# A change to a kernel

A Trainium2 kernel in Tile for eight cores. Each change is traced through the code before it is run; then its result is given, and at the end why.

## The inputs

From the reference program:

~~~python
D_MODEL = 1024
BATCH = 1
SEQ = 512
DEPTH = 1
N_META = 16
BLOCK_Q = 128
RMS_EPS = 1e-6
MLA_HEADS = 16
MLA_Q_RANK = 256
MLA_KV_RANK = 128
MLA_NOPE_DIM = 64
MLA_ROPE_DIM = 32
MLA_V_DIM = 64
MLA_WIDTH = MLA_HEADS * MLA_V_DIM
MLA_SCALE = 1.0 / math.sqrt(MLA_NOPE_DIM + MLA_ROPE_DIM)
ROPE_THETA = 10000.0
FOX_HEADS = 16
FOX_HEAD_DIM = 64
FOX_WIDTH = FOX_HEADS * FOX_HEAD_DIM
FOX_SCALE = 1.0 / math.sqrt(FOX_HEAD_DIM)
IN_SPLITS = (MLA_Q_RANK, MLA_KV_RANK, MLA_ROPE_DIM, MLA_WIDTH,
             FOX_WIDTH, FOX_WIDTH, FOX_WIDTH, FOX_HEADS, FOX_WIDTH,
             D_MODEL, D_MODEL)
IN_WIDTH = sum(IN_SPLITS)
kernel_name = 'hybrid_mla_fox_gated_merge'
_drawn_inputs = setup_float32
def setup_float32(seed: int = 0) -> dict:
    key = jax.random.key(0)
    ks = jax.random.split(key, 13)
    f32 = jnp.float32
    def gain(k, n):
        return 1.0 + 0.1 * jax.random.normal(k, (DEPTH, n), f32)
    def dense(k, fan_in, fan_out):
        return jax.random.normal(k, (DEPTH, fan_in, fan_out), f32) * fan_in ** -0.5
    return {
        'x': jax.random.normal(ks[0], (BATCH, SEQ, D_MODEL), f32),
        'meta_tokens': jax.random.normal(ks[1], (N_META, D_MODEL), f32),
        'pre_norm_g': gain(ks[2], D_MODEL),
        'w_in': dense(ks[3], D_MODEL, IN_WIDTH),
        'fox_forget_b': jax.random.uniform(ks[4], (DEPTH, FOX_HEADS), f32, 1.0, 4.0),
        'mla_q_norm_g': gain(ks[5], MLA_Q_RANK),
        'mla_kv_norm_g': gain(ks[6], MLA_KV_RANK),
        'w_uq': dense(ks[7], MLA_Q_RANK, MLA_HEADS * (MLA_NOPE_DIM + MLA_ROPE_DIM)),
        'w_ukv': dense(ks[8], MLA_KV_RANK, MLA_HEADS * (MLA_NOPE_DIM + MLA_V_DIM)),
        'w_br_mla': dense(ks[9], MLA_WIDTH, D_MODEL),
        'w_br_fox': dense(ks[10], FOX_WIDTH, D_MODEL),
        'w_out': dense(ks[11], D_MODEL, D_MODEL),
        'post_norm_g': gain(ks[12], D_MODEL),
    }
def setup_float32(seed=0):
    import zlib
    import numpy as np
    out = dict(_drawn_inputs(seed))
    spreads = {}
    factors = {}
    for name, (base, spread) in spreads.items():
        noise = np.random.default_rng([zlib.crc32(name.encode()), seed]).standard_normal(out[name].shape)
        drawn = base * np.exp(spread * noise) if base else spread * noise
        out[name] = __import__('jax').numpy.asarray(drawn.astype(out[name].dtype))
    for name, factor in factors.items():
        out[name] = (out[name] * factor).astype(out[name].dtype)
    return out
def setup_inputs():
    return {k: jnp.asarray(v).astype(jnp.bfloat16) for k, v in setup_float32(0).items()}
~~~

## The kernel

This version passes the check below.

~~~python
import math
import ml_dtypes
import numpy as np
from concourse import bass, bass_isa, mybir
BF = mybir.dt.bfloat16
F32 = mybir.dt.float32
ACT = mybir.ActivationFunctionType
ALU = mybir.AluOpType
AX = mybir.AxisListType
D = 1024
NM = 16
S = 512
L = S + NM
EPS = 1e-6
MLA_SCALE = 1.0 / math.sqrt(96.0)
FOX_SCALE = 0.125
O_LAT, O_ZM, O_FQ, O_FK, O_FV, O_F, O_ZF, O_G = 0, 416, 1440, 2464, 3488, 4512, 4528, 5552
G8 = [list(range(8))]
SHARD = ("core_a", "core_b", "hbm")
def input_shard_spec():
    return {
        "w_uq": (None, None, SHARD),
        "w_ukv": (None, None, SHARD),
        "fox_forget_b": (None, SHARD),
    }
ONES2 = float(np.array([1.0, 1.0], ml_dtypes.bfloat16).view(np.float32)[0])
def _rope_tables():
    half = 16
    inv = 10000.0 ** (-np.arange(half, dtype=np.float64) / half)
    ang = np.arange(L, dtype=np.float64)[:, None] * inv[None, :]
    c, s = np.cos(ang), np.sin(ang)
    ktab = np.concatenate([c, c, -s, s], axis=1).astype(np.float32)
    cq = np.concatenate([c.T, c.T], 0)[:, NM:]
    sq = np.concatenate([-s.T, s.T], 0)[:, NM:]
    qtab = np.concatenate([cq, sq], 0).astype(ml_dtypes.bfloat16)
    return ktab, qtab
def kernel(tc, ins, outs):
    nc = tc.nc
    PE, DVE, SC, GP, SP = nc.tensor, nc.vector, nc.scalar, nc.gpsimd, nc.sync
    out = outs[0]
    x, meta, w_in = ins["x"], ins["meta_tokens"], ins["w_in"]
    ktab_np, qtab_np = _rope_tables()
    ktab_d = nc.inline_tensor(ktab_np, name="ktab_c")
    qtab_d = nc.inline_tensor(qtab_np, name="qtab_c")
    with tc.block(schedule_with_timeline_sim=True):
        with (
            tc.sbuf_pool(name="sb", bufs=1) as sb,
            tc.sbuf_pool(name="wk", bufs=2) as wk,
            tc.psum_pool(name="ps", bufs=2) as ps,
        ):
            def T(shape, dt, name):
                return sb.tile(shape, dt, name=name)
            def pbf(name, tag):
                return ps.tile([128, 1024], BF, name=name, tag=tag, bufs=2)
            def pf(name, tag):
                return ps.tile([128, 512], F32, name=name, tag=tag, bufs=2)
            def behind(ins, other):
                tc.add_manual_dep(ins.ins, other.ins.name,
                                  mybir.DependencyInfo(mybir.DependencyClass.NoSync, mybir.DependencyReason.DATA),
                                  reason="issue order")
            def after(ins, other):
                tc.add_manual_dep(ins.ins, other.ins.name,
                                  mybir.DependencyInfo(mybir.DependencyClass.Sync, mybir.DependencyReason.DATA),
                                  reason="load pacing")
            gl = T([11, 128], BF, "gl")
            SC.dma_start(out=gl[0:8, :], in_=ins["pre_norm_g"][0, :].rearrange("(k p) -> k p", p=128))
            SC.dma_start(out=gl[8:10, :], in_=ins["mla_q_norm_g"][0, :].rearrange("(k p) -> k p", p=128))
            SC.dma_start(out=gl[10:11, :], in_=ins["mla_kv_norm_g"][:, :])
            xb = [T([128, D], BF, f"xb{b}") for b in range(4)]
            xo = T([80, D], BF, "xo")
            for b in range(4):
                SP.dma_start(out=xb[b][:], in_=x[0, 128 * b:128 * (b + 1), :])
            SP.dma_start(out=xo[64:80, :], in_=meta[:, :])
            pid = SP.partition_id()
            w_v = w_in[0].rearrange("(k p) n -> p k n", p=128)
            def wload(name, off, n):
                t = T([128, 8, n], BF, name)
                return t, SP.dma_start(out=t[:], in_=w_v[:, :, bass.ds(pid * n + off, n)])
            wfv = T([128, 8, 130], BF, "wfv")
            SP.dma_start(out=wfv[:, :, 0:128], in_=w_v[:, :, bass.ds(pid * 128 + O_FV, 128)])
            SP.dma_start(out=wfv[:, :, 128:130], in_=w_v[:, :, bass.ds(pid * 2 + O_F, 2)])
            fb = T([128, 2], BF, "fb")
            SP.dma_start(out=fb[:], in_=ins["fox_forget_b"][0:1, :].broadcast_to([128, 2]))
            SP.dma_start(out=xo[0:64, :], in_=x[0, bass.ds(pid * 64, 64), :])
            wlat = T([128, 8, 416], BF, "wlat")
            for h in range(2):
                SP.dma_start(out=wlat[:, 4 * h:4 * h + 4, :], in_=w_v[:, 4 * h:4 * h + 4, 0:416])
            ktab = T([80, 64], F32, "ktab")
            SP.dma_start(out=ktab[64:80, :], in_=ktab_d[0:NM, :])
            SP.dma_start(out=ktab[0:64, :], in_=ktab_d[bass.ds(pid * 64 + NM, 64), :])
            wfk, _ = wload("wfk", O_FK, 128)
            wfq, _ = wload("wfq", O_FQ, 128)
            wz = T([128, 8, 256], BF, "wz")
            SP.dma_start(out=wz[:, :, 128:256], in_=w_v[:, :, bass.ds(pid * 128 + O_ZF, 128)])
            SP.dma_start(out=wz[:, :, 0:128], in_=w_v[:, :, bass.ds(pid * 128 + O_ZM, 128)])
            wuq_r = T([128, 2, 192], BF, "wuq_r")
            SP.dma_start(out=wuq_r[:], in_=ins["w_uq"][0].rearrange("(k p) n -> p k n", p=128))
            wukv = T([128, 2, 128], BF, "wukv")
            for w in range(2):
                SP.dma_start(out=wukv[:, w, :].rearrange("p (h c) -> p h c", h=2),
                             in_=ins["w_ukv"][0].rearrange("p (h w c) -> p h w c", h=2, w=2)[:, :, w, :])
            qtab = T([128, 2, S], BF, "qtab")
            for h in range(2):
                SP.dma_start(out=qtab[64 - 64 * h:128 - 64 * h, h, :], in_=qtab_d[:, :])
            wg, _ = wload("wg", O_G, 256)
            held = []
            wbr = {}
            for nm in ("w_br_fox", "w_br_mla", "w_out"):
                wbr[nm] = T([128, 8, D], BF, nm)
                v = ins[nm][0].rearrange("(k p) n -> p k n", p=128)
                for h in range(8):
                    held.append(SP.dma_start(out=wbr[nm][:, h, :], in_=v[:, h, :]))
            wout = wbr["w_out"]
            gbc = T([128, 256], BF, "gbc")
            xr = T([128, 2, 256], BF, "xr")
            for j in range(4):
                held.append(SP.dma_start(out=gbc[32 * j:32 * j + 32, :],
                            in_=ins["post_norm_g"][0:1, 256 * j:256 * j + 256].broadcast_to([32, 256])))
                held.append(SP.dma_start(out=xr[32 * j:32 * j + 32, :, :],
                                         in_=x[0, bass.ds(pid * 64, 64), 256 * j:256 * j + 256]
                                         .rearrange("(c t) f -> t c f", c=2)))
            for i in range(4, len(held)):
                after(held[i], held[i - 4])
            SC.preload_act_table_set("natural_log_exp_and_others")
            ident = T([128, 128], BF, "ident")
            DVE.memset(ident[:], 1.0)
            GP.affine_select(out=ident[:], in_=ident[:], pattern=[[1, 128]], compare_op=ALU.is_equal, fill=0.0,
                             base=0, channel_multiplier=-1)
            W = T([128, 384], F32, "W")
            DVE.memset(W[:], 1.0)
            GP.affine_select(out=W[:], in_=W[:], pattern=[[1, 384]], compare_op=ALU.is_equal, fill=0.0,
                             base=-128, channel_multiplier=-1)
            identf = W[:, 128:256]
            warm = T([128, 512], BF, "warm")
            DVE.memset(warm[:].bitcast(F32), ONES2)
            wp = pf("warm", "o")
            for _ in range(7):
                PE.matmul(wp[:], lhsT=warm[:, 0:128], rhs=warm[:], start=True, stop=True)
            tri = T([128, L], BF, "tri")
            DVE.memset(tri[:].bitcast(F32), ONES2)
            GP.affine_select(out=tri[:], in_=tri[:], pattern=[[1, L]], compare_op=ALU.is_ge, fill=0.0,
                             base=0, channel_multiplier=-1)
            quad = T([128, 4, 32], F32, "quad")
            DVE.tensor_reduce(out=quad[:, 0, :], in_=W[:, 128:256].rearrange("p (q j) -> p j q", q=4), axis=AX.X, op=ALU.add)
            DVE.tensor_copy(out=quad[:, 1:4, :], in_=quad[:, 0:1, :].to_broadcast([128, 3, 32]))
            epst = T([128, 1], F32, "epst")
            DVE.memset(epst[:], EPS)
            KF = [T([128, L], BF, f"KF{h}") for h in range(2)]
            QF = [T([128, S], BF, f"QF{h}") for h in range(2)]
            KM = [T([128, L], BF, f"KM{h}") for h in range(2)]
            QM = [T([128, S], BF, f"QM{h}") for h in range(2)]
            VF = T([128, 5, 2, 65], BF, "VF")
            VM = T([128, 5, 2, 65], BF, "VM")
            LF = T([128, 5, 65], BF, "LF")
            PT = {(br, h): T([128, 6 * S], BF, f"P{br}{h}") for br in "fm" for h in range(2)}
            P = {k: t[:, 0:5 * S].rearrange("p (k c) -> p k c", k=5) for k, t in PT.items()}
            own0 = [(0, 64), (64, 128)]
            aug = [(64, 128), (0, 64)]
            for h in range(2):
                a, b = aug[h]
                DVE.memset(KF[h][a:b, :].bitcast(F32), ONES2)
                DVE.memset(QF[h][a:b, :], 0.0)
            DVE.memset(VF[:, :, :, 64:65], 2.0)
            GP.memset(qtab[0:64, 0, :], 1.0)
            GP.memset(qtab[64:128, 1, :], 1.0)
            DVE.memset(VM[:, :, :, 64:65], 2.0)
            DVE.memset(LF[:], 0.0)
            ss = T([128, 4], F32, "ss")
            sso = T([80, 1], F32, "sso")
            sqa = T([128, D], BF, "sqa")
            sqd = T([128, D], BF, "sqd")
            def square(b, src, n, eng, dst):
                if eng == "A":
                    return SC.activation(out=sqa[0:n, :], in_=src[0:n, :], func=ACT.Square, accum_out=dst)
                return DVE.scalar_tensor_tensor(out=sqd[0:n, :], in0=src[0:n, :], scalar=1.0, in1=src[0:n, :],
                                                op0=ALU.mult, op1=ALU.mult, accum_out=dst)
            square(0, xb[0], 128, "A", ss[:, 0:1])
            square(2, xb[2], 128, "A", ss[:, 2:3])
            gT = T([128, 11], F32, "gT")
            gp = pbf("gp", "mm")
            PE.transpose(gp[:, 0:11], gl[:], ident[0:11, 0:11])
            gcp = DVE.tensor_copy(out=gT[:], in_=gp[:, 0:11])
            def power(name, src, n, c):
                t = T([128, c], F32, name + "l")
                SC.activation(out=t[0:n, :], in_=src, func=ACT.Ln)
                r = T([128, c], F32, name)
                last = SC.activation(out=r[0:n, :], in_=t[0:n, :], func=ACT.Exp, scale=-0.5)
                return r, last
            uT = T([128, 8, L], BF, "uT")
            uo = T([128, 8, 80], BF, "uo")
            firstD = lastD = None
            for pr in range(2):
                for hf in range(2):
                    tp = pbf(f"tp{pr}{hf}", "w" if pr == 0 else "s")
                    for kk in range(4):
                        k = 4 * hf + kk
                        for b in range(2):
                            PE.transpose(tp[:, 256 * kk + 128 * b:256 * kk + 128 * b + 128],
                                         xb[2 * pr + b][:, 128 * k:128 * k + 128], ident[:])
                    c0 = NM + 256 * pr
                    for kk in range(4):
                        k = 4 * hf + kk
                        if hf == 0:
                            lastD = DVE.tensor_scalar(out=uT[:, k, c0:c0 + 256], in0=tp[:, 256 * kk:256 * kk + 256],
                                              scalar1=gT[:, k:k + 1], scalar2=None, op0=ALU.mult)
                            if pr == 0:
                                firstD = lastD
                        else:
                            lastA = SC.activation(out=uT[:, k, c0:c0 + 256], in_=tp[:, 256 * kk:256 * kk + 256], func=ACT.Copy,
                                          scale=gT[:, k:k + 1])
            tp = pbf("tpo", "mm")
            for k in range(8):
                PE.transpose(tp[:, 80 * k:80 * k + 80], xo[0:80, 128 * k:128 * k + 128], ident[0:80, 0:80])
            DVE.tensor_tensor(out=uo[:], in0=tp[:, 0:640].rearrange("p (k t) -> p k t", k=8),
                              in1=gT[:, 0:8].unsqueeze(2).to_broadcast([128, 8, 80]), op=ALU.mult)
            GP.tensor_copy(out=uT[:, :, 0:NM], in_=uo[:, :, 64:80])
            behind(square(1, xb[1], 128, "D", ss[:, 1:2]), firstD)
            behind(square(3, xb[3], 128, "D", ss[:, 3:4]), lastD)
            behind(square(4, xo, 80, "A", sso[:]), lastA)
            mcol = T([128, 4], F32, "mcol")
            DVE.tensor_scalar(out=mcol[:], in0=ss[:], scalar1=1.0 / D, scalar2=EPS, op0=ALU.mult, op1=ALU.add)
            r6 = T([128, 6], F32, "r6")
            DVE.memset(r6[:], 0.0)
            lcol = T([128, 4], F32, "lcol")
            SC.activation(out=lcol[:], in_=mcol[:], func=ACT.Ln)
            SC.activation(out=r6[:, 1:5], in_=lcol[:], func=ACT.Exp, scale=-0.5)
            rcol = r6[:, 1:5]
            mown = T([80, 1], F32, "mown")
            DVE.tensor_scalar(out=mown[:], in0=sso[:], scalar1=1.0 / D, scalar2=EPS, op0=ALU.mult, op1=ALU.add)
            rown, _ = power("rown", mown[:], 80, 1)
            mo = T([80, 2], F32, "mo")
            meps = T([80, 1], F32, "meps")
            DVE.tensor_scalar(out=meps[:], in0=mown[:], scalar1=EPS, scalar2=None, op0=ALU.mult)
            R = T([128, L], F32, "R")
            rps0 = pf("rps0", "s")
            rps1 = pf("rps1", "s")
            PE.matmul(rps1[:, 0:NM], lhsT=rown[0:80, 0:1].to_broadcast([80, 128]), rhs=W[0:80, 192:208], start=True,
                      stop=True)
            PE.matmul(rps1[:, 64:69], lhsT=W[:, 112:240], rhs=r6[:, 1:6], start=True, stop=False)
            PE.matmul(rps1[:, 64:69], lhsT=W[:, 240:368], rhs=r6[:, 0:5], start=False, stop=False)
            rlast = PE.matmul(rps1[:, 64:65], lhsT=W[0:80, 192:320], rhs=rown[0:80, 0:1], start=False, stop=True)
            rp = T([128, 5], F32, "rp")
            DVE.tensor_copy(out=rp[:], in_=rps1[:, 64:69])
            DVE.tensor_copy(out=R[:, 0:NM], in_=rps1[:, 0:NM])
            rhalf = T([128, 4], F32, "rhalf")
            DVE.tensor_scalar(out=rhalf[:], in0=rcol[:], scalar1=0.5, scalar2=None, op0=ALU.mult)
            fl = T([128, 5, 2], F32, "fl")
            DVE.memset(fl[:, 4, :], 0.0)
            late = []
            for g in range(2):
                vps = pf(f"vps{g}", "mm")
                kts = (1, 2, 3) if g == 0 else (4, 0)
                for j, kt in enumerate(kts):
                    n = 128 if kt < 4 else 16
                    for k in range(8):
                        PE.matmul(vps[0:n, 130 * j:130 * j + 130], lhsT=uT[:, k, 128 * kt:128 * kt + n], rhs=wfv[:, k, :],
                                  start=k == 0, stop=k == 7)
                for j, kt in enumerate(kts):
                    n = 128 if kt < 4 else 16
                    DVE.scalar_tensor_tensor(out=fl[0:n, kt, :], in0=vps[0:n, 130 * j + 128:130 * j + 130],
                                             scalar=rp[0:n, kt:kt + 1], in1=fb[0:n, :], op0=ALU.mult, op1=ALU.add)
                for j, kt in enumerate(kts):
                    n = 128 if kt < 4 else 16
                    vv = vps[0:n, 130 * j:130 * j + 128].rearrange("p (h c) -> p h c", h=2)
                    vf = SC.activation(out=VF[0:n, kt, :, 0:64], in_=vv, func=ACT.Copy, scale=rp[0:n, kt:kt + 1])
                    if g == 1:
                        late.append(vf)
            flf = fl[:].rearrange("p a b -> p (a b)")
            ab = T([128, 10], F32, "ab")
            SC.activation(out=ab[:], in_=flf, func=ACT.Abs)
            SC.activation(out=ab[:], in_=ab[:], func=ACT.Exp, scale=-1.0)
            lfa = SC.activation(out=ab[:], in_=ab[:], func=ACT.Ln, bias=1.0)
            lf = T([128, 10], F32, "lf")
            DVE.scalar_tensor_tensor(out=lf[:], in0=flf, scalar=0.0, in1=ab[:], op0=ALU.min, op1=ALU.subtract)
            lfv = lf[:].rearrange("p (a b) -> p a b", b=2)
            lh = T([128, 5, 4], BF, "lh")
            DVE.tensor_copy(out=lh[:, :, 0:2], in_=lfv)
            lfl = DVE.tensor_tensor(out=lh[:, :, 2:4], in0=lfv, in1=lh[:, :, 0:2], op=ALU.subtract)
            DVE.tensor_copy(out=LF[:, :, 64:65], in_=lfv[:, :, 0:1])
            DVE.tensor_copy(out=LF[:, :, 0:1], in_=lfv[:, :, 1:2])
            lat = pf("lat", "o")
            for k in range(8):
                PE.matmul(lat[0:80, 0:416], lhsT=uo[:, k, :], rhs=wlat[:, k, :], start=k == 0, stop=k == 7)
            ln = T([80, 512], BF, "ln")
            lsq = wk.tile([128, 256], BF, name="lsq", tag="lsq", bufs=1)
            sq_ = T([80, 2], F32, "lss")
            SC.activation(out=lsq[0:80, :], in_=lat[0:80, 0:256], func=ACT.Square, accum_out=sq_[:, 0:1])
            SC.activation(out=lsq[0:80, 0:128], in_=lat[0:80, 256:384], func=ACT.Square, accum_out=sq_[:, 1:2])
            for j, n in ((0, 256), (1, 128)):
                DVE.scalar_tensor_tensor(out=mo[:, j:j + 1], in0=sq_[:, j:j + 1], scalar=1.0 / n, in1=meps[:],
                                         op0=ALU.mult, op1=ALU.add)
            ro, lro = power("ro", mo[:], 80, 2)
            kt1 = T([80, 32], F32, "kt1")
            kt2 = T([80, 32], F32, "kt2")
            DVE.scalar_tensor_tensor(out=kt1[:], in0=lat[0:80, 384:416], scalar=rown[0:80, :], in1=ktab[:, 0:32], op0=ALU.mult,
                                     op1=ALU.mult)
            DVE.scalar_tensor_tensor(out=kt2[:, 0:16], in0=lat[0:80, 400:416], scalar=rown[0:80, :], in1=ktab[:, 32:48], op0=ALU.mult,
                                     op1=ALU.mult)
            DVE.scalar_tensor_tensor(out=kt2[:, 16:32], in0=lat[0:80, 384:400], scalar=rown[0:80, :], in1=ktab[:, 48:64], op0=ALU.mult,
                                     op1=ALU.mult)
            DVE.tensor_tensor(out=ln[:, 384:512].rearrange("p (r c) -> p r c", r=4),
                              in0=kt1[:].unsqueeze(1).to_broadcast([80, 4, 32]),
                              in1=kt2[:].unsqueeze(1).to_broadcast([80, 4, 32]), op=ALU.add)
            DVE.tensor_scalar(out=ln[:, 0:256], in0=lat[0:80, 0:256], scalar1=ro[0:80, 0:1], scalar2=None, op0=ALU.mult)
            DVE.tensor_scalar(out=ln[:, 256:384], in0=lat[0:80, 256:384], scalar1=ro[0:80, 1:2], scalar2=None, op0=ALU.mult)
            kps = pf("kps", "w")
            kpm = pf("kpm", "o")
            for k in range(8):
                km = PE.matmul(kps[:], lhsT=wfk[:, k, :], rhs=uT[:, k, NM:L], start=k == 0, stop=k == 7)
                behind(km, rlast)
            for k in range(8):
                PE.matmul(kpm[:, 0:NM], lhsT=wfk[:, k, :], rhs=uT[:, k, 0:NM], start=k == 0, stop=k == 7)
            for b in range(4):
                PE.matmul(rps0[:, 128 * b:128 * b + 128], lhsT=r6[:, b + 1:b + 2].to_broadcast([128, 128]), rhs=identf,
                          start=True, stop=True)
            behind(SC.copy(out=R[:, NM:L], in_=rps0[:]), lfa)
            for vf in late:
                behind(vf, lfa)
            for h in range(2):
                a, b = own0[h]
                ke = DVE.tensor_tensor(out=KF[h][a:b, NM:L], in0=kps[a:b, :], in1=R[a:b, NM:L], op=ALU.mult)
                behind(ke, lfl)
                ke = DVE.tensor_tensor(out=KF[h][a:b, 0:NM], in0=kpm[a:b, 0:NM], in1=R[a:b, 0:NM], op=ALU.mult)
                behind(ke, lfl)
            cps = pf("cps", "o")
            ones = tri[:, 400:528]
            for kt in range(5):
                n = 128 if kt < 4 else 16
                for t in range(kt + 1):
                    m = 128 if t < 4 else 16
                    mk = tri[0:m, 0:n] if t == kt else ones[0:m, 0:n]
                    PE.matmul(cps[0:n, 4 * kt:4 * kt + 4], lhsT=mk, rhs=lh[0:m, t, :], start=t == 0, stop=t == kt)
            ncum = T([128, 5, 2], F32, "ncum")
            ctmp = T([128, 5, 2], F32, "ctmp")
            for (p0, p1, a, b) in ((0, 128, 0, 4), (0, 16, 4, 5)):
                cv = cps[p0:p1, 4 * a:4 * b].rearrange("p (k c) -> p k c", c=4)
                DVE.tensor_copy(out=ctmp[p0:p1, a:b, :], in_=cv[:, :, 0:2])
                DVE.scalar_tensor_tensor(out=ncum[p0:p1, a:b, :], in0=cv[:, :, 2:4], scalar=-1.0, in1=ctmp[p0:p1, a:b, :],
                                         op0=ALU.mult, op1=ALU.subtract)
            rps = pf("rps", "mm")
            for kt in range(5):
                n = 128 if kt < 4 else 16
                qs = max(0, 128 * kt - NM)
                toff = NM if kt == 0 else 0
                PE.matmul(rps[0:65, qs:S], lhsT=LF[0:n, kt, :], rhs=tri[0:n, toff:toff + S - qs], start=kt == 0,
                          stop=kt == 4)
            qps = pf("qps", "w")
            for k in range(8):
                PE.matmul(qps[:], lhsT=wfq[:, k, :], rhs=uT[:, k, NM:L], start=k == 0, stop=k == 7)
            tpl = pbf("tpl", "o")
            for c in range(4):
                PE.transpose(tpl[:, 80 * c:80 * c + 80], ln[:, 128 * c:128 * c + 128], ident[0:80, 0:80])
            lat_tx = T([128, 4, 64], BF, "lat_tx")
            lat_m = T([128, 4, NM], BF, "lat_m")
            tv = tpl[:, 0:320].rearrange("p (c t) -> p c t", c=4)
            DVE.tensor_tensor(out=lat_tx[:, 0:3, :], in0=tv[:, 0:3, 0:64],
                              in1=gT[:, 8:11].unsqueeze(2).to_broadcast([128, 3, 64]), op=ALU.mult)
            DVE.tensor_copy(out=lat_tx[:, 3, :], in_=tv[:, 3, 0:64])
            DVE.tensor_tensor(out=lat_m[:, 0:3, :], in0=tv[:, 0:3, 64:80],
                              in1=gT[:, 8:11].unsqueeze(2).to_broadcast([128, 3, NM]), op=ALU.mult)
            DVE.tensor_copy(out=lat_m[:, 3, :], in_=tv[:, 3, 64:80])
            lat_rx = T([128, 8, 256], BF, "lat_rx")
            with tc.collective(replica_groups=G8, shared_outs=[lat_rx[:]], sems=1, stream="lat") as cc:
                (rs_,) = cc.sems
                inc = cc.remote_dma_broadcast_einops(lat_rx[:], lat_tx[:].rearrange("p c t -> p (c t)"), remote_sem=rs_,
                                                     repeat="R p f -> S p R f")
                cc.wait_inc(rs_, inc, acquire=[lat_rx[:]])
            lrx = lat_rx[:].rearrange("p r (c t) -> p r c t", c=4)
            for h in range(2):
                a, b = own0[h]
                DVE.tensor_tensor(out=QF[h][a:b, :], in0=qps[a:b, :], in1=R[a:b, NM:L], op=ALU.mult)
            SC.activation(out=QF[0][64:65, :], in_=rps[64:65, :], func=ACT.Copy, scale=1.0 / FOX_SCALE)
            qrow = SC.activation(out=QF[1][0:1, :], in_=rps[0:1, :], func=ACT.Copy, scale=1.0 / FOX_SCALE)
            pre = SC.preload_act_table_set("exp_and_others")
            behind(pre, qrow)
            behind(pre, lro)
            szt = T([128, 4, 256], F32, "szt")
            rsum = T([128, 4, 4], F32, "rsum")
            og = {br: T([128, 4, 128], BF, "og" + br) for br in "fm"}
            otx = T([128, 2, S], BF, "otx")
            orx = T([128, 16, 64], BF, "orx")
            def scores(br, h, Q, K, scale):
                p = P[(br, h)]
                GP.memset(PT[(br, h)][:, S:S + 4 * 640].rearrange("p (k c) -> p k c", c=640)[:, :, 0:112], 0.0)
                for kt in range(5):
                    n = 128 if kt < 4 else 16
                    qs = max(0, 128 * kt - NM)
                    sp = pf(f"s{br}{h}{kt}", "s")
                    last_s[0] = PE.matmul(sp[0:n, 0:S - qs], lhsT=K[:, 128 * kt:128 * kt + n], rhs=Q[:, qs:S], start=True,
                                          stop=True)
                    bias = ncum[0:n, kt, h:h + 1] if br == "f" else 0.0
                    SC.activation(out=p[0:n, kt, qs:S], in_=sp[0:n, 0:S - qs], func=ACT.Exp, scale=scale, bias=bias)
                    w = 112 if kt == 0 else n
                    GP.affine_select(out=p[0:n, kt, qs:qs + w], in_=p[0:n, kt, qs:qs + w], pattern=[[1, w]],
                                     compare_op=ALU.is_ge, fill=0.0, base=NM if kt == 0 else 0, channel_multiplier=-1)
            vcount = []
            last_s = [None]
            def values(br, h, V, zoff, idx, tag="o"):
                p = P[(br, h)]
                op = pf(f"o{br}{h}{len(vcount)}", tag)
                vcount.append(0)
                for qb in range(4):
                    for kt in range(qb + 2):
                        n = 128 if kt < 4 else 16
                        PE.matmul(op[:, 65 * qb:65 * qb + 65], lhsT=p[0:n, kt, 128 * qb:128 * qb + 128],
                                  rhs=V[0:n, kt, h, :], start=kt == 0, stop=kt == qb + 1)
                ov = op[:, 0:260].rearrange("p (q c) -> p q c", c=65)
                DVE.reciprocal(out=rsum[:, idx, :], in_=ov[:, :, 64])
                for qb in range(4):
                    DVE.scalar_tensor_tensor(out=og[br][:, qb, 64 * h:64 * h + 64], in0=ov[:, qb, 0:64],
                                             scalar=rsum[:, idx, qb:qb + 1], in1=szt[:, qb, zoff + 64 * h:zoff + 64 * h + 64],
                                             op0=ALU.mult, op1=ALU.mult)
            onesc = T([128, 1], F32, "onesc")
            DVE.memset(onesc[:], 1.0)
            lot = [None]
            ltp = [None]
            flag = T([1, 1], mybir.dt.int32, "flag")
            SF = T([128, S], F32, "SF")
            SM = T([128, S], F32, "SM")
            ST = T([128, 5, S], F32, "ST")
            def turn(tag, brs):
                for i, br in enumerate(brs):
                    tp = pbf("tpg" + br + tag, tag)
                    for qb in range(4):
                        ltp[0] = PE.transpose(tp[:, 128 * qb:128 * qb + 128], og[br][:, qb, :], ident[:])
                    lot[0] = DVE.tensor_copy(out=otx[:, "fm".index(br), :], in_=tp[:, 0:512])
            def guard():
                sv = rsum[:].rearrange("p a b -> p (a b)")
                cl = T([128, 16], F32, "cl")
                ok = T([128, 16], F32, "ok")
                cnt = T([128, 1], F32, "cnt")
                DVE.tensor_scalar(out=cl[:], in0=sv, scalar1=1e-30, scalar2=1e20, op0=ALU.max, op1=ALU.min)
                DVE.scalar_tensor_tensor(out=ok[:], in0=cl[:], scalar=1.0, in1=sv, op0=ALU.mult, op1=ALU.is_equal,
                                         accum_out=cnt[:])
                fp = pf("flg", "mm")
                PE.matmul(fp[0:1, 0:1], lhsT=cnt[:], rhs=onesc[:], start=True, stop=True)
                DVE.tensor_copy(out=flag[:], in_=fp[0:1, 0:1])
                turn("mm", "m")
            def again(last_gate):
                fv = nc.values_load(flag[0:1, 0:1], min_val=0, max_val=2048,
                                    engines=[mybir.EngineType.PE, mybir.EngineType.DVE, mybir.EngineType.Activation,
                                             mybir.EngineType.Pool])
                with tc.If(fv != 2048):
                    for br, h in (("f", 0), ("f", 1), ("m", 0), ("m", 1)):
                        Q, K, V, scale, zoff, i0 = ((QF, KF, VF, FOX_SCALE, 128, 0) if br == "f" else
                                                    (QM, KM, VM, MLA_SCALE, 0, 2))
                        for kt in range(5):
                            n = 128 if kt < 4 else 16
                            qs = max(0, 128 * kt - NM)
                            sp = pf(f"t{br}{h}{kt}", "s")
                            behind(PE.matmul(sp[0:n, 0:S - qs], lhsT=K[h][:, 128 * kt:128 * kt + n], rhs=Q[h][:, qs:S],
                                             start=True, stop=True), last_gate)
                            bias = ncum[0:n, kt, h:h + 1] if br == "f" else 0.0
                            DVE.memset(ST[:, kt, :], -1e30)
                            if br == "f":
                                DVE.tensor_scalar(out=ST[0:n, kt, qs:S], in0=sp[0:n, 0:S - qs], scalar1=scale, scalar2=bias,
                                                  op0=ALU.mult, op1=ALU.add)
                            else:
                                DVE.tensor_scalar(out=ST[0:n, kt, qs:S], in0=sp[0:n, 0:S - qs], scalar1=scale, scalar2=None,
                                                  op0=ALU.mult)
                            w = 112 if kt == 0 else n
                            GP.affine_select(out=ST[0:n, kt, qs:qs + w], in_=ST[0:n, kt, qs:qs + w], pattern=[[1, w]],
                                             compare_op=ALU.is_ge, fill=-1e30, base=NM if kt == 0 else 0,
                                             channel_multiplier=-1)
                        DVE.tensor_tensor(out=SM[:], in0=ST[:, 0, :], in1=ST[:, 1, :], op=ALU.max)
                        for kt in (2, 3, 4):
                            DVE.tensor_tensor(out=SM[:], in0=SM[:], in1=ST[:, kt, :], op=ALU.max)
                        GP.partition_all_reduce(SF[:], SM[:], 128, bass_isa.ReduceOp.max)
                        for kt in range(5):
                            n = 128 if kt < 4 else 16
                            qs = max(0, 128 * kt - NM)
                            DVE.tensor_tensor(out=ST[0:n, kt, qs:S], in0=ST[0:n, kt, qs:S], in1=SF[0:n, qs:S],
                                              op=ALU.subtract)
                            SC.activation(out=P[(br, h)][0:n, kt, qs:S], in_=ST[0:n, kt, qs:S], func=ACT.Exp)
                        values(br, h, V, zoff, i0 + h, "s")
                    turn("s", "fm")
            def ship():
                after(held[20], lot[0])
                with tc.collective(replica_groups=G8, shared_outs=[orx[:]], sems=1, stream="o") as cc:
                    (rs_,) = cc.sems
                    inc = cc.remote_dma_broadcast_einops(orx[:].rearrange("p (r b) t -> p r b t", r=8),
                                                         otx[:].rearrange("p b (s t) -> p b s t", s=8),
                                                         remote_sem=rs_, rearrange="R p b S t -> S p R b t")
                    cc.wait_inc(rs_, inc, acquire=[orx[:]])
            scores("f", 0, QF[0], KF[0], FOX_SCALE)
            wuq = T([128, 2, 2, 128], BF, "wuq")
            for dst, src, h in (((0, 64), 0, 0), ((64, 96), 64, 0), ((96, 112), 80, 0), ((112, 128), 64, 0),
                                ((0, 32), 160, 1), ((32, 48), 176, 1), ((48, 64), 160, 1), ((64, 128), 96, 1)):
                n = dst[1] - dst[0]
                GP.tensor_copy(out=wuq[:, :, h, dst[0]:dst[1]], in_=wuq_r[:, :, src:src + n])
            ckv = T([128, L], BF, "ckv")
            GP.tensor_copy(out=ckv[:, 0:NM], in_=lat_m[:, 2, :])
            DVE.tensor_copy(out=ckv[:, NM:L].rearrange("p (r t) -> p r t", r=8), in_=lrx[:, :, 2, :])
            for h in range(2):
                a, b = aug[h]
                GP.tensor_copy(out=KM[h][a:b, 0:NM], in_=lat_m[a:b, 3, :])
                GP.tensor_copy(out=KM[h][a:b, NM:L].rearrange("p (r t) -> p r t", r=8), in_=lrx[a:b, :, 3, :])
            def qup(h):
                qp = pf(f"qp{h}", "mm")
                for c in range(2):
                    PE.matmul(qp[:], lhsT=wuq[:, c, h, :], rhs=lrx[:, :, c, :], start=c == 0, stop=c == 1)
                DVE.tensor_tensor(out=QM[h][:], in0=qp[:], in1=qtab[:, h, :], op=ALU.mult)
            qup(0)
            knp = pf("knp", "o")
            wk_n = wukv[:, 0, :]
            PE.matmul(knp[:], lhsT=wk_n, rhs=ckv[:, NM:L], start=True, stop=True)
            knm = pf("knm", "mm")
            PE.matmul(knm[:, 0:NM], lhsT=wk_n, rhs=ckv[:, 0:NM], start=True, stop=True)
            for h in range(2):
                a, b = own0[h]
                if h == 1:
                    SC.copy(out=KM[h][a:b, NM:L], in_=knp[a:b, :])
                else:
                    DVE.tensor_copy(out=KM[h][a:b, NM:L], in_=knp[a:b, :])
                DVE.tensor_copy(out=KM[h][a:b, 0:NM], in_=knm[a:b, 0:NM])
            qup(1)
            vmp = pf("vmp", "mm")
            vmt = pf("vmt", "mm")
            for kt in range(5):
                n = 128 if kt < 4 else 16
                dst = vmp[:, 128 * kt:128 * kt + 128] if kt < 4 else vmt[0:n, 0:128]
                PE.matmul(dst, lhsT=ckv[:, 128 * kt:128 * kt + n], rhs=wukv[:, 1, :], start=True, stop=True)
            DVE.tensor_copy(out=VM[:, 0:4, :, 0:64], in_=vmp[:].rearrange("p (k h c) -> p k h c", k=4, h=2))
            DVE.tensor_copy(out=VM[0:16, 4, :, 0:64], in_=vmt[0:16, 0:128].rearrange("p (h c) -> p h c", h=2))
            scores("f", 1, QF[1], KF[1], FOX_SCALE)
            scores("m", 0, QM[0], KM[0], MLA_SCALE)
            scores("m", 1, QM[1], KM[1], MLA_SCALE)
            for g in range(2):
                zp = pf(f"zp{g}", "w")
                for j in range(2):
                    qb = 2 * g + j
                    for k in range(8):
                        PE.matmul(zp[:, 256 * j:256 * j + 256], lhsT=uT[:, k, NM + 128 * qb:NM + 128 * qb + 128],
                                  rhs=wz[:, k, :], start=k == 0, stop=k == 7)
                th = wk.tile([128, 512], F32, name=f"th{g}", tag="th", bufs=2)
                for j in range(2):
                    SC.activation(out=th[:, 256 * j:256 * j + 256], in_=zp[:, 256 * j:256 * j + 256], func=ACT.Tanh,
                                  scale=rhalf[:, 2 * g + j:2 * g + j + 1])
                DVE.scalar_tensor_tensor(out=szt[:, 2 * g:2 * g + 2, :].rearrange("p a b -> p (a b)"), in0=th[:], scalar=1.0,
                                         in1=zp[:], op0=ALU.add, op1=ALU.mult)
                GP.tensor_tensor(out=szt[:, 2 * g:2 * g + 2, :], in0=szt[:, 2 * g:2 * g + 2, :],
                                 in1=rcol[:, 2 * g:2 * g + 2].unsqueeze(2).to_broadcast([128, 2, 256]), op=ALU.mult)
            values("f", 0, VF, 128, 0)
            values("f", 1, VF, 128, 1)
            turn("mm", "f")
            values("m", 0, VM, 0, 2)
            values("m", 1, VM, 0, 3)
            guard()
            gtx = T([128, 2, S], BF, "gtx")
            grx = T([128, 16, 64], BF, "grx")
            gps = [pf(f"gps{j}", "w") for j in range(2)]
            for j in range(2):
                for k in range(8):
                    gm = PE.matmul(gps[j][:], lhsT=wg[:, k, 128 * j:128 * j + 128], rhs=uT[:, k, NM:L], start=k == 0,
                                   stop=k == 7)
                    behind(gm, last_s[0] if j == 0 and k < 6 else ltp[0])
            again(gm)
            for j in range(2):
                th = wk.tile([128, 512], F32, name=f"tg{j}", tag="th", bufs=2)
                behind(DVE.tensor_tensor(out=th[:], in0=gps[j][:], in1=R[:, NM:L], op=ALU.mult), lot[0])
                last_tanh = SC.activation(out=gtx[:, j, :], in_=th[:], func=ACT.Tanh, scale=0.5)
            ship()
            with tc.collective(replica_groups=G8, shared_outs=[grx[:]], sems=1, stream="g") as cc:
                (rs_,) = cc.sems
                inc = cc.remote_dma_broadcast_einops(grx[:].rearrange("p (r j) t -> p r j t", r=8),
                                                     gtx[:].rearrange("p j (s t) -> p j s t", s=8), remote_sem=rs_,
                                                     rearrange="R p j S t -> S p R j t")
                cc.wait_inc(rs_, inc, acquire=[grx[:]])
            pre = SC.preload_act_table_set("natural_log_exp_and_others")
            behind(pre, last_tanh)
            def ybranch(br, w, hf):
                yp = pf(f"y{br}{hf}", "s" if br == "f" else "o")
                for c in range(4):
                    ct = 4 * hf + c
                    for k in range(8):
                        PE.matmul(yp[:, 64 * c:64 * c + 64], lhsT=w[:, k, 128 * ct:128 * ct + 128],
                                  rhs=orx[:, 2 * k + "fm".index(br), :], start=k == 0, stop=k == 7)
                return yp[:, 0:256].rearrange("p (c t) -> p c t", c=4)
            uf = T([128, 8, 64], F32, "uf")
            um = T([128, 8, 64], F32, "um")
            mT = T([128, 8, 64], BF, "mT")
            for hf in range(2):
                yv = ybranch("f", wbr["w_br_fox"], hf)
                a, b = 4 * hf, 4 * hf + 4
                DVE.scalar_tensor_tensor(out=uf[:, a:b, :], in0=grx[:, 8 + a:8 + b, :], scalar=1.0, in1=yv, op0=ALU.add,
                                         op1=ALU.mult)
            for hf in range(2):
                yv = ybranch("m", wbr["w_br_mla"], hf)
                a, b = 4 * hf, 4 * hf + 4
                DVE.scalar_tensor_tensor(out=um[:, a:b, :], in0=grx[:, a:b, :], scalar=1.0, in1=yv, op0=ALU.add,
                                         op1=ALU.mult)
                DVE.tensor_tensor(out=mT[:, a:b, :], in0=uf[:, a:b, :], in1=um[:, a:b, :], op=ALU.add)
            mg = [T([128, 256], F32, f"mg{c}") for c in range(2)]
            ftx = [T([128, 256], BF, f"ftx{c}") for c in range(2)]
            frx = [T([128, 8, 256], BF, f"frx{c}") for c in range(2)]
            for c in range(2):
                xp = pf(f"xp{c}", "w")
                for k in range(8):
                    for j in range(4):
                        PE.matmul(xp[32 * j:32 * j + 32, 0:256], lhsT=mT[:, k, 32 * c:32 * c + 32],
                                  rhs=wout[:, k, 256 * j:256 * j + 256], start=k == 0, stop=k == 7,
                                  tile_position=(0, 32 * j))
                sqx = T([128, 256], BF, f"sqx{c}")
                fss = T([128, 1], F32, f"fss{c}")
                SC.activation(out=sqx[:], in_=xp[:, 0:256], func=ACT.Square, scale=0.5, accum_out=fss[:])
                DVE.scalar_tensor_tensor(out=mg[c][:], in0=xp[:, 0:256], scalar=0.5, in1=gbc[:], op0=ALU.mult,
                                         op1=ALU.mult)
                fsp = pf(f"fsp{c}", "mm")
                PE.matmul(fsp[:, 0:1], lhsT=quad[:].rearrange("p a b -> p (a b)"), rhs=fss[:], start=True, stop=True)
                rl = T([128, 1], F32, f"rl{c}")
                SC.activation(out=rl[:], in_=fsp[:, 0:1], func=ACT.Ln, scale=1.0 / D, bias=epst[:])
                rr = T([128, 1], F32, f"rr{c}")
                SC.activation(out=rr[:], in_=rl[:], func=ACT.Exp, scale=-0.5)
                DVE.scalar_tensor_tensor(out=ftx[c][:], in0=mg[c][:], scalar=rr[:], in1=xr[:, c, :], op0=ALU.mult,
                                         op1=ALU.add)
                ov = out[0].rearrange("(r c t) (j f) -> c j t r f", c=2, t=32, j=4)
                for e in range(2):
                    a, b = 64 * e, 64 * e + 64
                    with tc.collective(replica_groups=G8, shared_outs=[frx[c][a:b]], sems=1, stream=f"fin{c}{e}") as cc:
                        (rs_,) = cc.sems
                        inc = cc.remote_dma_broadcast_einops(frx[c][a:b], ftx[c][a:b], remote_sem=rs_,
                                                             repeat="R p f -> S p R f")
                        cc.wait_inc(rs_, inc, acquire=[frx[c][a:b]])
                    for j in (2 * e, 2 * e + 1):
                        (SP if j % 2 == 0 else SC).dma_start(out=ov[c, j], in_=frx[c][32 * j:32 * j + 32, :, :])
~~~

## The check

Each version is built for the chip and then run in the instruction-level simulator with its race detector on. The run must end, and the outputs must be finite and agree with the reference within bounds. A version can fail by a data race, a semaphore race, a deadlock, NaN or inf, wrong values, a read of memory that it has not written, or a refusal by the build. The simulator fills memory that was never written with NaN and refuses most reads of bytes that still belong to an earlier tile. Tile gives a tile its slot at its first write; tiles of one tag take their slots in the order in which the code first writes them, while other ready work may be reordered; a deadlock over slots is found when the kernel is built.

## Change 1, to the kernel above

~~~diff
--- before.py
+++ after.py
@@ -71,8 +71,10 @@
             for b in range(4):
                 SP.dma_start(out=xb[b][:], in_=x[0, 128 * b:128 * (b + 1), :])
             SP.dma_start(out=xo[64:80, :], in_=meta[:, :])
+            w_v = w_in[0].rearrange("(k p) n -> p k n", p=128)
+            wlat = T([128, 8, 416], BF, "wlat")
+            SP.dma_start(out=wlat[:, 0:4, :], in_=w_v[:, 0:4, 0:416])
             pid = SP.partition_id()
-            w_v = w_in[0].rearrange("(k p) n -> p k n", p=128)
             def wload(name, off, n):
                 t = T([128, 8, n], BF, name)
                 return t, SP.dma_start(out=t[:], in_=w_v[:, :, bass.ds(pid * n + off, n)])
@@ -82,9 +84,7 @@
             fb = T([128, 2], BF, "fb")
             SP.dma_start(out=fb[:], in_=ins["fox_forget_b"][0:1, :].broadcast_to([128, 2]))
             SP.dma_start(out=xo[0:64, :], in_=x[0, bass.ds(pid * 64, 64), :])
-            wlat = T([128, 8, 416], BF, "wlat")
-            for h in range(2):
-                SP.dma_start(out=wlat[:, 4 * h:4 * h + 4, :], in_=w_v[:, 4 * h:4 * h + 4, 0:416])
+            SP.dma_start(out=wlat[:, 4:8, :], in_=w_v[:, 4:8, 0:416])
             ktab = T([80, 64], F32, "ktab")
             SP.dma_start(out=ktab[64:80, :], in_=ktab_d[0:NM, :])
             SP.dma_start(out=ktab[0:64, :], in_=ktab_d[bass.ds(pid * 64 + NM, 64), :])
@@ -208,9 +208,11 @@
                         else:
                             lastA = SC.activation(out=uT[:, k, c0:c0 + 256], in_=tp[:, 256 * kk:256 * kk + 256], func=ACT.Copy,
                                           scale=gT[:, k:k + 1])
-            tp = pbf("tpo", "mm")
+            tp = pbf("tpo", "o")
+            tpos = []
             for k in range(8):
-                PE.transpose(tp[:, 80 * k:80 * k + 80], xo[0:80, 128 * k:128 * k + 128], ident[0:80, 0:80])
+                tpo = PE.transpose(tp[:, 80 * k:80 * k + 80], xo[0:80, 128 * k:128 * k + 128], ident[0:80, 0:80])
+                tpos.append(tpo)
             DVE.tensor_tensor(out=uo[:], in0=tp[:, 0:640].rearrange("p (k t) -> p k t", k=8),
                               in1=gT[:, 0:8].unsqueeze(2).to_broadcast([128, 8, 80]), op=ALU.mult)
             GP.tensor_copy(out=uT[:, :, 0:NM], in_=uo[:, :, 64:80])
@@ -253,8 +255,11 @@
                 for j, kt in enumerate(kts):
                     n = 128 if kt < 4 else 16
                     for k in range(8):
-                        PE.matmul(vps[0:n, 130 * j:130 * j + 130], lhsT=uT[:, k, 128 * kt:128 * kt + n], rhs=wfv[:, k, :],
+                        vm_ = PE.matmul(vps[0:n, 130 * j:130 * j + 130], lhsT=uT[:, k, 128 * kt:128 * kt + n], rhs=wfv[:, k, :],
                                   start=k == 0, stop=k == 7)
+                if g == 0:
+                    for t in tpos:
+                        behind(t, vm_)
                 for j, kt in enumerate(kts):
                     n = 128 if kt < 4 else 16
                     DVE.scalar_tensor_tensor(out=fl[0:n, kt, :], in0=vps[0:n, 130 * j + 128:130 * j + 130],
@@ -322,6 +327,25 @@
                 behind(ke, lfl)
                 ke = DVE.tensor_tensor(out=KF[h][a:b, 0:NM], in0=kpm[a:b, 0:NM], in1=R[a:b, 0:NM], op=ALU.mult)
                 behind(ke, lfl)
+            tpl = pbf("tpl", "o")
+            for c in range(4):
+                PE.transpose(tpl[:, 80 * c:80 * c + 80], ln[:, 128 * c:128 * c + 128], ident[0:80, 0:80])
+            lat_tx = T([128, 4, 64], BF, "lat_tx")
+            lat_m = T([128, 4, NM], BF, "lat_m")
+            tv = tpl[:, 0:320].rearrange("p (c t) -> p c t", c=4)
+            DVE.tensor_tensor(out=lat_tx[:, 0:3, :], in0=tv[:, 0:3, 0:64],
+                              in1=gT[:, 8:11].unsqueeze(2).to_broadcast([128, 3, 64]), op=ALU.mult)
+            DVE.tensor_copy(out=lat_tx[:, 3, :], in_=tv[:, 3, 0:64])
+            DVE.tensor_tensor(out=lat_m[:, 0:3, :], in0=tv[:, 0:3, 64:80],
+                              in1=gT[:, 8:11].unsqueeze(2).to_broadcast([128, 3, NM]), op=ALU.mult)
+            DVE.tensor_copy(out=lat_m[:, 3, :], in_=tv[:, 3, 64:80])
+            lat_rx = T([128, 8, 256], BF, "lat_rx")
+            with tc.collective(replica_groups=G8, shared_outs=[lat_rx[:]], sems=1, stream="lat") as cc:
+                (rs_,) = cc.sems
+                inc = cc.remote_dma_broadcast_einops(lat_rx[:], lat_tx[:].rearrange("p c t -> p (c t)"), remote_sem=rs_,
+                                                     repeat="R p f -> S p R f")
+                cc.wait_inc(rs_, inc, acquire=[lat_rx[:]])
+            lrx = lat_rx[:].rearrange("p r (c t) -> p r c t", c=4)
             cps = pf("cps", "o")
             ones = tri[:, 400:528]
             for kt in range(5):
@@ -347,25 +371,6 @@
             qps = pf("qps", "w")
             for k in range(8):
                 PE.matmul(qps[:], lhsT=wfq[:, k, :], rhs=uT[:, k, NM:L], start=k == 0, stop=k == 7)
-            tpl = pbf("tpl", "o")
-            for c in range(4):
-                PE.transpose(tpl[:, 80 * c:80 * c + 80], ln[:, 128 * c:128 * c + 128], ident[0:80, 0:80])
-            lat_tx = T([128, 4, 64], BF, "lat_tx")
-            lat_m = T([128, 4, NM], BF, "lat_m")
-            tv = tpl[:, 0:320].rearrange("p (c t) -> p c t", c=4)
-            DVE.tensor_tensor(out=lat_tx[:, 0:3, :], in0=tv[:, 0:3, 0:64],
-                              in1=gT[:, 8:11].unsqueeze(2).to_broadcast([128, 3, 64]), op=ALU.mult)
-            DVE.tensor_copy(out=lat_tx[:, 3, :], in_=tv[:, 3, 0:64])
-            DVE.tensor_tensor(out=lat_m[:, 0:3, :], in0=tv[:, 0:3, 64:80],
-                              in1=gT[:, 8:11].unsqueeze(2).to_broadcast([128, 3, NM]), op=ALU.mult)
-            DVE.tensor_copy(out=lat_m[:, 3, :], in_=tv[:, 3, 64:80])
-            lat_rx = T([128, 8, 256], BF, "lat_rx")
-            with tc.collective(replica_groups=G8, shared_outs=[lat_rx[:]], sems=1, stream="lat") as cc:
-                (rs_,) = cc.sems
-                inc = cc.remote_dma_broadcast_einops(lat_rx[:], lat_tx[:].rearrange("p c t -> p (c t)"), remote_sem=rs_,
-                                                     repeat="R p f -> S p R f")
-                cc.wait_inc(rs_, inc, acquire=[lat_rx[:]])
-            lrx = lat_rx[:].rearrange("p r (c t) -> p r c t", c=4)
             for h in range(2):
                 a, b = own0[h]
                 DVE.tensor_tensor(out=QF[h][a:b, :], in0=qps[a:b, :], in1=R[a:b, NM:L], op=ALU.mult)
@@ -382,17 +387,25 @@
             def scores(br, h, Q, K, scale):
                 p = P[(br, h)]
                 GP.memset(PT[(br, h)][:, S:S + 4 * 640].rearrange("p (k c) -> p k c", c=640)[:, :, 0:112], 0.0)
-                for kt in range(5):
-                    n = 128 if kt < 4 else 16
-                    qs = max(0, 128 * kt - NM)
-                    sp = pf(f"s{br}{h}{kt}", "s")
-                    last_s[0] = PE.matmul(sp[0:n, 0:S - qs], lhsT=K[:, 128 * kt:128 * kt + n], rhs=Q[:, qs:S], start=True,
-                                          stop=True)
-                    bias = ncum[0:n, kt, h:h + 1] if br == "f" else 0.0
-                    SC.activation(out=p[0:n, kt, qs:S], in_=sp[0:n, 0:S - qs], func=ACT.Exp, scale=scale, bias=bias)
-                    w = 112 if kt == 0 else n
-                    GP.affine_select(out=p[0:n, kt, qs:qs + w], in_=p[0:n, kt, qs:qs + w], pattern=[[1, w]],
-                                     compare_op=ALU.is_ge, fill=0.0, base=NM if kt == 0 else 0, channel_multiplier=-1)
+                for kts in ((0,), (1,), (2, 3, 4)):
+                    sp = pf(f"s{br}{h}{kts[0]}", "s")
+                    c = 0
+                    cols = []
+                    for kt in kts:
+                        n = 128 if kt < 4 else 16
+                        qs = max(0, 128 * kt - NM)
+                        last_s[0] = PE.matmul(sp[0:n, c:c + S - qs], lhsT=K[:, 128 * kt:128 * kt + n], rhs=Q[:, qs:S],
+                                              start=True, stop=True)
+                        cols.append(c)
+                        c += S - qs
+                    for kt, c in zip(kts, cols):
+                        n = 128 if kt < 4 else 16
+                        qs = max(0, 128 * kt - NM)
+                        bias = ncum[0:n, kt, h:h + 1] if br == "f" else 0.0
+                        SC.activation(out=p[0:n, kt, qs:S], in_=sp[0:n, c:c + S - qs], func=ACT.Exp, scale=scale, bias=bias)
+                        w = 112 if kt == 0 else n
+                        GP.affine_select(out=p[0:n, kt, qs:qs + w], in_=p[0:n, kt, qs:qs + w], pattern=[[1, w]],
+                                         compare_op=ALU.is_ge, fill=0.0, base=NM if kt == 0 else 0, channel_multiplier=-1)
             vcount = []
             last_s = [None]
             def values(br, h, V, zoff, idx, tag="o"):
@@ -505,7 +518,7 @@
             wk_n = wukv[:, 0, :]
             PE.matmul(knp[:], lhsT=wk_n, rhs=ckv[:, NM:L], start=True, stop=True)
             knm = pf("knm", "mm")
-            PE.matmul(knm[:, 0:NM], lhsT=wk_n, rhs=ckv[:, 0:NM], start=True, stop=True)
+            kn = PE.matmul(knm[:, 0:NM], lhsT=wk_n, rhs=ckv[:, 0:NM], start=True, stop=True)
             for h in range(2):
                 a, b = own0[h]
                 if h == 1:
@@ -530,8 +543,10 @@
                 for j in range(2):
                     qb = 2 * g + j
                     for k in range(8):
-                        PE.matmul(zp[:, 256 * j:256 * j + 256], lhsT=uT[:, k, NM + 128 * qb:NM + 128 * qb + 128],
-                                  rhs=wz[:, k, :], start=k == 0, stop=k == 7)
+                        zm = PE.matmul(zp[:, 256 * j:256 * j + 256], lhsT=uT[:, k, NM + 128 * qb:NM + 128 * qb + 128],
+                                       rhs=wz[:, k, :], start=k == 0, stop=k == 7)
+                        if g == 1:
+                            behind(zm, kn)
                 th = wk.tile([128, 512], F32, name=f"th{g}", tag="th", bufs=2)
                 for j in range(2):
                     SC.activation(out=th[:, 256 * j:256 * j + 256], in_=zp[:, 256 * j:256 * j + 256], func=ACT.Tanh,
~~~

### Trace

1. The diff, hunk by hunk.
 - `w_v` moves up, and `wlat` is created and its half `0:4` loaded before `partition_id()`.
 - Half `4:8` of `wlat` is loaded at the old place, with the same bytes.
 - `tpo` moves from PSUM tag "mm" to "o", and its 8 transposes are collected in `tpos`.
 - The `vps0` matmuls are named `vm_`; every `tpos` entry gets `behind(t, vm_)`.
 - The `tpl`/`lat_tx`/`lat_m`/`lat_rx` block and its collective move ahead of `cps`.
 - The block is deleted from its old place after `qps`.
 - `scores` packs kt 2, 3, 4 into one "s" bank.
 - The `knm` matmul is named `kn`.
 - The `zp1` matmuls get `behind(zm, kn)`.

2. Loads. `w_v` needs only `w_in`, which is bound at the top. `wload`, `wfv` and `wz` read `w_v` after its new line. The old loop with h=0 and h=1 wrote k 0..3 and 4..7; the two new lines write the same ranges, columns 0:416. The first reader, `rhs=wlat[:, k, :]`, runs k over 0..7, all written. The new first load uses no `pid`. `held` is untouched, so the chain `held[i-4]` keeps its indices. The tile shapes are the same, so SBUF use does not grow.

3. Does the forward edge `behind(t, vm_)` close a cycle? It makes each transpose of `tpo` issue after the last `vps0` matmul, which is traced later. The passing code already has a forward edge, `behind(vf, lfa)` on `late`, so the direction itself is usable. What matters is what `vm_` needs. For g=0, kts is (1, 2, 3): the lhsT columns are 128..255, 256..383 and 384..511 of `uT`. The main writers fill 16..271 (pr=0) and 272..527 (pr=1). The meta columns 0..15 are written by `GP.tensor_copy(out=uT[:, :, 0:NM], in_=uo[:, :, 64:80])`, which descends from `tpo`. kt 1, 2, 3 touch none of those 16 columns; only kt=0, in g=1, does. So no data edge runs from `tpo` to `vm_`.

4. One doubt remains in step 3. `uT[:, :, 0:16]` is a strided access whose flat span runs over the row from element 0 to 7·528+15, while `uT[:, 1, 128:256]` lies inside that span without sharing an element. A tracker comparing only spans would order GP before `vps0` and make the cycle tpo → uo → GP copy → vm_ → tpo. The lines that show the tracker's precision are not printed. On actual elements the accesses are disjoint, so the doubt stays as residual risk rather than a finding.

5. Slot edges into `vm_`. Tag "mm" is now gp, vps0, vps1, rps, qp0, knm, qp1, vmp, vmt. `vps0` takes the second, unused slot and does not wait on `tpo`. `vps1` takes `gp`'s slot, freed by `gcp`. `rps` takes `vps0`'s slot, whose readers are the `fl` and `VF` writes of g=0; these need `rp`, from `rps1`. `rps1` uses `rown` and `r6`, which come from the squares of `xb` and `xo` and never from `tpo`. No loop appears here.

6. Tag "o" in first-write order: warm (slot 0), tpo (1), lat (warm's), kpm (tpo's), tpl (lat's), cps (kpm's), knp.
 - `lat` needs `uo`, the sole product of `tpo`, and warm's slot, freed after 7 matmuls.
 - `kpm` needs `tpo` read by the `uo` multiply, which `lat` already awaited.
 - `tpl` needs all readers of `lat` done: the squares, `kt1`, `kt2` and the two `ln` scalings. The transposes read `ln`, so they follow those anyway.
 - `cps` needs `kpm` read by the two `ke` writes of columns 0:NM; these are behind `lfl`, which comes from `fl` and not from `cps`.
 Every release precedes the request. A [128,1024] bf16 tile and a [128,512] fp32 tile are both 2 KiB, so sharing a tag wastes nothing; four tags of two still make eight banks.

7. Moved latent block. Names before use: `ln` is fully written (0:256, 256:384, 384:512), `gT`, `ident` and `lat` are earlier, and `G8` is global. `lat_tx[:, 0:3]` and `[:, 3]` cover all 4 slices, as does `lat_m`. The later readers `lrx` and `lat_m` in `ckv`, `KM` and `qup` stay after. The block crossed `cps`, `ncum`, `ctmp`, `rps` and `qps`, none of which reads or writes its tiles. The collective keeps its own `wait_inc(..., acquire=[lat_rx[:]])`, so the wait travels with the broadcast. `lat_rx` has no earlier access. No GP compute line stood between the two positions, so nothing new there is stuck behind the wait.

8. The packed scores bank. The starts qs for kt 2, 3, 4 are 240, 368, 496, giving widths 272, 144, 16; `cols` = 0, 272, 416, ending at 432 ≤ 512. kt=0 has qs 0 and width 512; kt=1 has qs 112 and width 400. Could a later `start=True` destroy an earlier score? The Trainium skill's PSUM page says the flag clears the bank's written bits but not its data, and each product here is a single matmul with K over 128 partitions, so nothing accumulates afterwards. The columns are disjoint.

9. Reads against writes in that bank. All three matmuls are traced before the first `ACT.Exp` on it. Matmul versus ScalarE on one bank × quadrant would be a collision, but Tile serializes any same-bank pair of two engines within a tile, so the first Exp waits for the third matmul. Offsets match: kt=4 reads `sp[0:16, 416:432]` into `p[0:16, 4, 496:512]`, exactly what that matmul wrote. Masks keep w = 112, 128, 128, 128, 16. The rows of kt=4 above 16 are neither written nor read.

10. Slot flow in "s". Each call now takes 3 tiles instead of 5; each is released after its Exp calls, which need `ncum` only. `last_s[0]` is still the kt=4 matmul, and the gate edge to it stays backward. `c`, `n` and `cols` are locals of `scores`; the loop `for t in tpos` shadows no function, since `T` is a different name.

11. `behind(zm, kn)`. `kn` is traced before `zp1`. It waits on `ckv[:, 0:NM]`, copied from `lat_m`, and on `rps`'s slot (`qp0` having taken `vps1`'s). `rps` is read by the two Q-row activations. None of this needs `zp1`, `szt` or `values`. Tag "w" goes kps, qps, zp0, zp1, gps0, gps1, with `zp1` taking `qps`'s slot, freed after the QF products. The edge is acyclic.

12. Activation tables: `pre` stays behind `qrow` and `lro`; `qrow` follows `rps`, hence `LF`, hence `lfa`. The relation is unaffected by the move.

13. Weighing. No fault follows from the printed lines. The riskiest new ordering is `tpo` behind `vm_`, closed by `kts = (1, 2, 3) if g == 0`, which keeps `vps0` off the meta columns; the only remaining way to fail is a build-time cycle from a coarse overlap test. The forecast is a pass.

Verdict before the run: it passes the check (chance of passing: 83 in 100).

### Result

The version passed the check.

## Why change 1 passed

A near version deadlocked:

~~~text
concourse.bass_interp.DeadlockException: Deadlock detected!
Tile zp0_649 (needed by I-650, InstMatmult from kernel.py::546) is waiting for a slot of tag 'w' of pool 'ps' (bufs=2); all of that tag's slots are held by kps_434, qps_506.
If the tiles on a line above must be live at the same time, raise bufs= for their tag or give some of them another tag.
Core 0, ins I-172, InstDMACopy from kernel.py::112 deadlocked waiting for instruction I-1118, InstTensorCopy from kernel.py::439 to complete in instruction I-172
Core 0, ins I-178, InstDMACopy from kernel.py::117 deadlocked waiting for instruction I-172, InstDMACopy from kernel.py::112 to complete in instruction I-178
[cut]
~~~

From that version to this one:

~~~diff
--- before.py
+++ after.py
@@ -209,5 +209,5 @@
                             lastA = SC.activation(out=uT[:, k, c0:c0 + 256], in_=tp[:, 256 * kk:256 * kk + 256], func=ACT.Copy,
                                           scale=gT[:, k:k + 1])
-            tp = pbf("tpo", "mm")
+            tp = pbf("tpo", "o")
             tpos = []
             for k in range(8):
~~~

The riskiest new line is `behind(t, vm_)`: all eight `tpo` transposes issue after the last `vps0` matmul, although `tpo` is written earlier in the code. That holds only if nothing makes `vps0` wait for `tpo`. Two lines ensure it.

`tp = pbf("tpo", "o")` takes `tpo` off the tag of `vps0`. The check's rule is that tiles of one tag are first written in code order. Under "mm" the order would be gp, tpo, vps0, so the first `vps0` matmul would need `tpo` written first, while every `tpo` write needs `vm_`: a cycle, whatever slots are free. Under "o" the next tiles after `tpo` are `lat` and `kpm`, and no such edge points at `vps0`.

`kts = (1, 2, 3) if g == 0` keeps `vps0` off `uT` columns 0:16, which come from `tpo` through `uo`.

The near version differs only in that tag and deadlocked. Its message names no "mm" tile; it shows `zp0` waiting on tag 'w', held by `kps` and `qps`. That is likely downstream: without `vps0` there is no `fl`, so neither `lfl`, which the `KF` products reading `kps` follow, nor `lfa`, which the copy into `R` needed by the `QF` products follows. The stalled loads fit `after(held[20], lot[0])` and then `after(held[i], held[i - 4])`, likely.

On a chip. No chip run of this version is shown, and a pass in the simulator leaves that open.

The trace in hindsight. The forecast was right. Step 5 decided it: "`vps0` takes the second, unused slot and does not wait on `tpo`". Step 13 credits only the `kts` line; the "o" tag is equally necessary, as the near run shows.

Step 5's list for "mm" ends at `vmt`; `tpgfmm`, `flg`, `tpgmmm` and `fsp0`/`fsp1` follow in code order. Step 6's list for "o" ends at `knp`; the four tiles of `values` and `ym0`/`ym1` follow. Step 11's list for "w" leaves out `tp00` and `tp01` before `kps`, and `xp0` and `xp1` after `gps1`; the slot it gives `zp1` is still right. Step 7 speaks of lines stuck behind the wait, but `cc.wait_inc` by default only declares a count that later accesses to `lat_rx` wait for, and it holds no engine. Step 9, "neither written nor read", holds for the bank; in `p`, the memset zeroes kt=4 columns 384 to 495 on all 128 partitions, so there only the read half holds. Step 10, "which need `ncum` only": each Exp also needs its scores, and the "m" calls use bias 0.0.

The pass settles step 4's doubt about overlap tracking, which rested on unprinted builder code: no such cycle arose.

To carry over. When a manual dependency puts a tile's writers behind a later tile's instruction, check that the two tiles do not share a pool tag, since first writes within a tag follow code order, and that the later instruction reads nothing derived from the first tile.
